# A change to a kernel

A Trainium2 kernel in Tile. Each change is traced through the code before it is run; then its result is given, and at the end why.

## The inputs

From the reference program:

~~~python
D_MODEL = 1024
BATCH = 1
SEQ = 512
DEPTH = 2
MIX_WIDTH = 2 * D_MODEL
N_GROUPS = 4
GROUP_WIDTH = MIX_WIDTH // N_GROUPS
N_IN_SPLITS = 10
IN_WIDTH = N_IN_SPLITS * GROUP_WIDTH
EPS = 1e-6
S5_CH = 16
S5_GROUPS = GROUP_WIDTH // S5_CH
S5_STATE = 64
S5_DT_MIN = 1e-3
S5_DT_MAX = 1e-1
DA_HEADS = 4
DA_HEAD_DIM = GROUP_WIDTH // DA_HEADS // 2
DA_V_DIM = 2 * DA_HEAD_DIM
ROPE_THETA = 500000.0
ROPE_DIMS = DA_HEAD_DIM // 4
Q_BLOCK = 128
LRU_BLOCKS = 8
LRU_BLOCK_DIM = GROUP_WIDTH // LRU_BLOCKS
LRU_C = 8.0
CONV_WIDTH = 4
MEM_TOKENS = 256
MEM_HEADS = 4
MEM_HEAD_DIM = GROUP_WIDTH // MEM_HEADS
kernel_name = "hymba_s5_diffattn_rglru_memory"
F32 = jnp.float32
~~~

The reference program's inputs, by name, type and shape:

~~~text
x: float32 [1, 512, 1024]
mem: float32 [1, 256, 1024]
positions: int32 [1, 512]
norm_g: float32 [2, 1024]
w_in: float32 [2, 1024, 5120]
w_out: float32 [2, 2048, 1024]
s5_lambda_re: float32 [2, 32, 64]
s5_lambda_im: float32 [2, 32, 64]
s5_log_dt: float32 [2, 32]
s5_b_re: float32 [2, 32, 64, 16]
s5_b_im: float32 [2, 32, 64, 16]
s5_c_re: float32 [2, 32, 16, 64]
s5_c_im: float32 [2, 32, 16, 64]
s5_d: float32 [2, 32, 16]
s5_w_glu: float32 [2, 512, 1024]
da_lambda_q1: float32 [2, 64]
da_lambda_k1: float32 [2, 64]
da_lambda_q2: float32 [2, 64]
da_lambda_k2: float32 [2, 64]
da_subln_g: float32 [2, 128]
lru_conv_w: float32 [2, 4, 512]
lru_conv_b: float32 [2, 512]
lru_w_a: float32 [2, 8, 64, 64]
lru_b_a: float32 [2, 512]
lru_w_x: float32 [2, 8, 64, 64]
lru_b_x: float32 [2, 512]
lru_lambda: float32 [2, 512]
mem_norm_g: float32 [2, 1024]
w_mem_kv: float32 [2, 1024, 1024]
final_norm_g: float32 [1024]
~~~

## The kernel

This version passes the check below. Parts that the changes do not touch are left out, as marked.

~~~python
import math
from contextlib import ExitStack
import numpy as np
import concourse.bass as bass
import concourse.tile as tile
from concourse import mybir
from concourse._compat import with_exitstack
F32 = mybir.dt.float32
F32R = mybir.dt.float32r
BF16 = mybir.dt.bfloat16
I32 = mybir.dt.int32
AF = mybir.ActivationFunctionType
ALU = mybir.AluOpType
AX = mybir.AxisListType
P = 128
D = 1024
L = 512
NT = L // P
DEPTH = 2
GW = 512
EPS = 1e-6
MEMT = 256
T = 4
NC = L // T
ROPE_THETA = 500000.0
ORDER = ["q v k kv cx au cg bg mq ag mg gl oAM0 oAM1 oBC0 oBC1".split(),
         "q k cx v kv au mq bg mg ag cg gl oAM0 oAM1 oBC0 oBC1".split()]
C_ID, C_DM, C_IF, C_KEEP, C_CM, C_END = 0, 128, 144, 152, 152, 280
def shape_constants():
    c = np.zeros((P, C_END), np.float32)
    c[:, C_ID:C_ID + 128] = np.eye(P)
    dm = np.zeros((2, T, 16, 16), np.float32)
    dm[:, 0] = np.eye(16)
    c[:, C_DM:C_DM + 16] = dm.reshape(P, 16)
    q, k = np.arange(P)[:, None], np.arange(P)[None, :]
    c[:, C_CM:C_CM + 128] = np.where(k > q, np.float32(-1e30), np.float32(0))
    c[:, C_IF:C_IF + 8] = (np.float32(ROPE_THETA)
                           ** (-np.arange(0, 16, 2, dtype=np.float32) / np.float32(16)))[None]
    return c
MEM_AHEAD = 2
BD_AHEAD = 3
S5P_AT = 2
D_MEM = (3, 2, 1)
D_S5 = (1, 1, 2, 2, 1, 2)
D_AT = 2
class Streams:
    def __init__(self):
        self.now = 0
        self.hook = lambda: None
        self.live = {}
    def start(self, name, gen):
        self.live[name] = [gen, self.now]
    def step(self, name):
        s = self.live[name]
        try:
            d = next(s[0])
            s[1] = self.now + (1 if d is None else d)
        except StopIteration:
            del self.live[name]
    def tick(self):
        self.now += 1
        self.hook()
        for name in list(self.live):
            if name in self.live and self.live[name][1] <= self.now:
                self.step(name)
    def join(self, *names):
        while any(n in self.live for n in names):
            self.tick()
@with_exitstack
def tile_kernel(ctx: ExitStack, tc: tile.TileContext, A, out):
    nc = tc.nc
    V, S, G, PE = nc.vector, nc.scalar, nc.gpsimd, nc.tensor
    const = ctx.enter_context(tc.tile_pool(name="const", bufs=1))
    wpool = ctx.enter_context(tc.tile_pool(name="wpool", bufs=2))
    big = ctx.enter_context(tc.tile_pool(name="big", bufs=14))
    mid = ctx.enter_context(tc.tile_pool(name="mid", bufs=4))
    sm2 = ctx.enter_context(tc.tile_pool(name="sm2", bufs=10))
    tiny = ctx.enter_context(tc.tile_pool(name="tiny", bufs=2))
    ps = ctx.enter_context(tc.tile_pool(name="ps", bufs=1, space=bass.MemoryType.PSUM))
    uid = [0]
    def nm(s):
        uid[0] += 1
        return f"{s}_{uid[0]}"
    def b8(shape, name, dtype=F32):
        return big.tile(shape, dtype, tag="b8", name=nm(name))
    def b4(shape, name, dtype=F32):
        return mid.tile(shape, dtype, tag="b4", name=nm(name))
    def b2(shape, name, dtype=F32):
        return sm2.tile(shape, dtype, tag="b2", name=nm(name))
    def ti(n, name):
        return tiny.tile([P, n], F32, tag=name, name=nm(name))
    def acc(shape=(P, 512)):
        return ps.tile(list(shape), F32, tag="acc", bufs=4, name=nm("acc"))
    def sc2(shape):
        return ps.tile(list(shape), F32, tag="sc", bufs=1, name=nm("sc"))
    def tp(shape=(P, 4, 128)):
        return ps.tile(list(shape), F32, tag="tp", bufs=2, name=nm("tp"))
    def ms(shape):
        return ps.tile(list(shape), F32, tag="tp", bufs=2, name=nm("ms"))
# ... lines 100 to 104 left out
    NRAW, NHI, NLO = 2, 3, 3
    def w_dma(upto):
        while loaded[0] < min(upto, len(pieces)):
            w_load(loaded[0])
            loaded[0] += 1
    def w_load(i):
        src = pieces[i]
        raw = wpool.tile([P, 1024], F32, tag="raw", bufs=NRAW, name=nm("raw"))
        if len(src.shape) == 3:
            nc.sync.dma_start(out=raw.rearrange("p (a b) -> p a b", a=src.shape[1]), in_=src)
        else:
            dst = raw.rearrange("p (a b c) -> p a b c", a=src.shape[1], b=src.shape[2])
            for j in range(src.shape[2]):
                nc.sync.dma_start(out=dst[:, :, j], in_=src[:, :, j])
        wbuf[i] = raw
    def w_split(i, pool_):
        while split[pool_] < min(i + 1, len(pieces)):
            j = split[pool_]
            split[pool_] += 1
            if pool_ == "hi":
                hi = wpool.tile([P, 1024], F32R, tag="whi", bufs=NHI, name=nm("whi"))
                S.copy(hi, wbuf[j])
                wbuf[j] = (wbuf[j], hi)
            else:
                w_split(j, "hi")
                raw, hi = wbuf[j]
                lo = wpool.tile([P, 1024], F32R, tag="wlo", bufs=NLO, name=nm("wlo"))
# ... lines 132 to 134 left out
    def w_use(i):
        w_split(i + NHI - 1, "hi")
        w_split(i + NLO - 1, "lo")
        return wbuf.pop(i)
    xr = A["x"].rearrange("o (t p) d -> p (o t) d", p=P)
    xd = ctx.enter_context(tc.tile_pool(name="xd", bufs=1, space=bass.MemoryType.DRAM)).tile([L, D], F32, tag="xd", name="xd")
    xdr = xd.rearrange("(t p) d -> p t d", p=P)
    xt = {}
    def new_x():
        xt[0] = b8([P, 2, D], "x")
        xt[1] = b8([P, 2, D], "x")
    def xs(t):
        return xt[t // 2][:, t % 2, :]
    new_x()
    cst = const.tile([P, C_KEEP], F32, tag="cst", name="cst")
    grow = b4([1, D], "grow")
    one = b2([1, P], "one")
    V.memset(one, 1.0)
    def kview(w):
        return w.rearrange("(k p) c -> p k c", p=P)
    w_in, w_out = A["w_in"], A["w_out"]
    plan = []
    COL = {n: i * GW for i, n in enumerate(["au", "ag", "q", "k", "v", "bg", "cx", "cg", "mq", "mg"])}
    def add(l, n, u, ps_):
        plan.append((l, n, u, list(range(len(pieces), len(pieces) + len(ps_)))))
        pieces.extend(ps_)
    def cm_pieces(w, c0):
        v = kview(w[:, c0:c0 + 256])
        return [v[:, 0:4], v[:, 4:8]]
    def tm_pieces(w, c0):
        v = kview(w[:, c0:c0 + 512])
        return [v[:, 2 * i:2 * i + 2] for i in range(v.shape[1] // 2)]
    for l in range(DEPTH):
        for n in ORDER[l]:
            if n == "kv":
                for u in range(2):
                    add(l, "mk", u, cm_pieces(A["w_mem_kv"][l], 256 * u))
                add(l, "mv", 0, tm_pieces(A["w_mem_kv"][l], 512))
            elif n == "gl":
                w = A["s5_w_glu"][l].rearrange("(k p) (s c) -> p k s c", p=P, s=2)
                for u in range(2):
                    add(l, "gl", u, [w[:, 2 * i:2 * i + 2, :, 256 * u:256 * u + 256] for i in range(2)])
            elif n[0] == "o":
                ps_ = []
                for g in n[1:3]:
                    r0 = 512 * "ABCM".index(g)
                    ps_ += tm_pieces(w_out[l, r0:r0 + 512], 512 * int(n[3]))
                add(l, "o", n[1:], ps_)
            elif n in ("q", "k", "v", "au"):
                add(l, n, 0, tm_pieces(w_in[l], COL[n]))
            else:
                for u in range(2):
                    add(l, n, u, cm_pieces(w_in[l], COL[n] + 256 * u))
    eps_t = const.tile([P, 1], F32, tag="eps", name="eps")
    V.memset(eps_t, EPS)
    sq0 = ti(1, "sq0")
    S.activation(sq0, eps_t, AF.Sqrt)
    posi = const.tile([P, NT], I32, tag="posi", name="posi")
    nc.sync.dma_start(out=xs(0), in_=xr[:, 0, :])
    S.dma_start(out=grow, in_=A["norm_g"][0:1, :])
    ident = cst[:, C_ID:C_ID + 128]
    nc.sync.dma_start(out=cst[:, C_ID:C_KEEP], in_=A["consts"][:, C_ID:C_KEEP])
    for t in range(1, NT):
# ... lines 198 to 200 left out
    for half in range(2):
        PE.matmul(gnp[:, half], one, grow[:, 512 * half:512 * half + 512], start=True, stop=True)
    gnb = gnp.rearrange("p a b -> p (a b)")
    nc.sync.dma_start(out=posi, in_=A["positions"].rearrange("o (t p) -> p (o t)", p=P))
# ... lines 205 to 220 left out
    for i, n in enumerate(["da_lambda_q1", "da_lambda_k1", "da_lambda_q2", "da_lambda_k2"]):
        nc.sync.dma_start(out=dal[:, i], in_=A[n].partition_broadcast(P))
    def rstd_of(src, width, junk):
        ss = ti(1, "ss")
        S.activation(junk, src, AF.Square, accum_out=ss)
        sd = ti(1, "sd")
        S.activation(sd, ss, AF.Sqrt, scale=1.0 / width, bias=eps_t)
        r = ti(1, "rstd")
        V.reciprocal(r, sd)
        return r
    def norm_h(t):
        h = b4([P, D], "h")
        r = rstd_of(xs(t), D, h)
        scale_h(h, t, r)
        return h
    def scale_h(h, t, r):
        for half in range(2):
            c = slice(512 * half, 512 * half + 512)
            V.scalar_tensor_tensor(out=h[:, c], in0=xs(t)[:, c], scalar=r, in1=cur["gnb"][:, c], op0=ALU.mult, op1=ALU.mult)
    lastins = {}
    def transpose_split(h, hi, lo, c0):
        for half in range(2):
            pt = tp()
            for k in range(4):
                kk = half * 4 + k
                lastins["pe"] = PE.transpose(pt[:, k, :], h[:, kk * 128:(kk + 1) * 128], ident)
            dh = hi[half][:, :, c0:c0 + 128]
            lastins["act"] = S.copy(dh, pt)
            lastins["dve"] = V.tensor_tensor(out=lo[half][:, :, c0:c0 + 128], in0=pt, in1=dh, op=ALU.subtract)
    cur = {"gnb": gnb}
    def new_hT():
        cur["hi"] = [b8([P, 4, L], "hThi", F32R), b8([P, 4, L], "hThi", F32R)]
        cur["lo"] = [b8([P, 4, L], "hTlo", F32R), b8([P, 4, L], "hTlo", F32R)]
# ... lines 254 to 266 left out
    pv = const.tile([P, DEPTH, 81], F32, tag="pv", name="pv")
    S.copy(pv, pvp)
    lre, lim = pv[:, :, 0:16], pv[:, :, 16:32]
    def c32(name, n=16):
        return const.tile([P, DEPTH, n], F32, tag=name, name=name)
    def tt(o, a, b, op):
        V.tensor_tensor(out=o, in0=a, in1=b, op=op)
# ... lines 274 to 279 left out
    dsum = const.tile([P, 2, DEPTH], F32, tag="dsum", name="dsum")
# ... lines 281 to 288 left out
    S.activation(e4, e4, AF.Exp, scale=-1.0)
    ang = b2([P, 64], "ang")
    posf = const.tile([P, NT], F32, tag="posf", name="posf")
# ... lines 292 to 296 left out
    MAGIC = 12582912.0
# ... lines 298 to 311 left out
    sn = const.tile([P, 64], F32, tag="sn", name="sn")
    cs = const.tile([P, 64], F32, tag="cs", name="cs")
    S.activation(sn, ang, AF.Sin)
    S.activation(cs, ang, AF.Sin, scale=0.5)
# ... lines 316 to 321 left out
    apr = const.tile([P, DEPTH, 16, 5], F32, tag="apr", name="apr")
    api = const.tile([P, DEPTH, 16, 5], F32, tag="api", name="api")
# ... lines 324 to 327 left out
    apr2 = const.tile([P, 32, 4], F32, tag="apr2", name="apr2")
    api2 = const.tile([P, 32, 4], F32, tag="api2", name="api2")
    nlam = const.tile([P, DEPTH], F32, tag="nlam", name="nlam")
    sbg = const.tile([P, DEPTH], F32, tag="sbg", name="sbg")
    hb = c32("hb", 8)
    def params():
# ... lines 334 to 337 left out
        def cmul(o, a, b):
            tt(tA, apr[:, :, :, a], apr[:, :, :, b], ALU.mult)
            tt(tB, api[:, :, :, a], api[:, :, :, b], ALU.mult)
            tt(apr[:, :, :, o], tA, tB, ALU.subtract)
            tt(tA, apr[:, :, :, a], api[:, :, :, b], ALU.mult)
            tt(tB, api[:, :, :, a], apr[:, :, :, b], ALU.mult)
            tt(api[:, :, :, o], tA, tB, ALU.add)
# ... lines 345 to 352 left out
        def dbl(co, so, ci, si):
            tt(tA, si, si, ALU.mult)
            V.scalar_tensor_tensor(out=tB, in0=si, scalar=2.0, in1=ci, op0=ALU.mult, op1=ALU.mult)
            V.tensor_scalar(out=co, in0=tA, scalar1=-2.0, scalar2=1.0, op0=ALU.mult, op1=ALU.add)
            V.tensor_copy(so, tB)
# ... lines 358 to 364 left out
        V.reciprocal(rden, rden)
        V.tensor_scalar(out=nr, in0=apr[:, :, :, 1], scalar1=1.0, scalar2=None, op0=ALU.subtract)
        tt(tA, nr, lre, ALU.mult)
        tt(tB, ni, lim, ALU.mult)
# ... lines 369 to 371 left out
        tt(tB, nr, lim, ALU.mult)
        tt(tA, tA, tB, ALU.subtract)
        tt(f_im, tA, rden, ALU.mult)
        yield
        yield
        tt(nlam, dsum[:, 1, :], dsum[:, 0, :], ALU.subtract)
        LAM_INIT = [0.8 - 0.6 * math.exp(-0.3 * l) for l in range(DEPTH)]
        for l in range(DEPTH):
            V.tensor_scalar(out=nlam[:, l:l + 1], in0=nlam[:, l:l + 1], scalar1=-LAM_INIT[l], scalar2=None, op0=ALU.add)
        for l in range(DEPTH):
            V.tensor_scalar(out=sbg[:, l:l + 1], in0=pv[:, l, 32:33], scalar1=0.5 * (1.0 - LAM_INIT[l]), scalar2=None, op0=ALU.mult)
        V.tensor_scalar(out=z4, in0=e4, scalar1=2.0, scalar2=None, op0=ALU.add)
        V.reciprocal(z4, z4)
        tt(z4, z4, e4, ALU.mult)
        tt(zz, z4, z4, ALU.mult)
        V.tensor_scalar(out=pl, in0=zz, scalar1=2.0 / 17, scalar2=2.0 / 15, op0=ALU.mult, op1=ALU.add)
        for n in (13, 11, 9, 7, 5, 3, 1):
            if n in (11, 5):
                yield
            tt(pl, pl, zz, ALU.mult)
            V.tensor_scalar(out=pl, in0=pl, scalar1=2.0 / n, scalar2=None, op0=ALU.add)
        tt(pl, pl, z4, ALU.mult)
        V.tensor_scalar(out=cpos, in0=llam, scalar1=-1.0, scalar2=0.0, op0=ALU.mult, op1=ALU.max)
        tt(cpos, cpos, pl, ALU.add)
        V.tensor_scalar(out=hb, in0=pv[:, :, 53:61], scalar1=0.5, scalar2=None, op0=ALU.mult)
        V.tensor_scalar(out=cneg, in0=cpos, scalar1=-4.0, scalar2=None, op0=ALU.mult)
        V.tensor_scalar(out=cpos, in0=cpos, scalar1=4.0, scalar2=None, op0=ALU.mult)
    idb = const.tile([P, P], BF16, tag="idb", name="idb")
    cmb = const.tile([P, P], BF16, tag="cmb", name="cmb")
    V.tensor_copy(idb, ident)
    V.tensor_copy(cmb, cmk)
    nsum = const.tile([P, NT], F32, tag="nsum", name="nsum")
    mrs = const.tile([P, 2], F32, tag="mrs", name="mrs")
    WT = [const.tile([P, 4, 2, 64], F32, tag=f"WT{i}", name=f"WT{i}") for i in range(2)]
    VV = [const.tile([P, 4, 2, T, 16], F32, tag=f"VV{i}", name=f"VV{i}") for i in range(2)]
    MT = const.tile([P, 2, T, 4, 16], F32, tag="MT", name="MT")
    for t_ in WT + VV + [MT]:
        G.memset(t_, 0.0)
    late.close()
    def cm_block(rhs, nk, evac, ids, ncol=L):
        hi, lo = rhs
        a = [acc(), acc()]
        nh = nk // 2
        for hf, pid in enumerate(ids):
            whi, wlo = (w.rearrange("p (k c) -> p k c", k=nh) for w in w_use(pid))
            for j in range(2):
                c = slice(j * 128, (j + 1) * 128)
                i = 0
                for kk in range(nh):
                    k = hf * nh + kk
                    for w, h in ((whi, hi), (whi, lo), (wlo, hi)):
                        PE.matmul(a[j][:, :ncol], w[:, kk, c], h(k), start=(hf == 0 and i == 0),
                                  stop=(hf == 1 and i == 3 * nh - 1))
                        i += 1
                if hf == 1:
                    evac(j, a[j])
                yield
    def tm_block(lhs, evac, ids, tiles=NT, late=False):
        hi, lo = lhs
        a = [acc() for _ in range(tiles)]
        np_ = len(ids)
        wv = {}
        def mm(p, t):
            whi, wlo = wv[p]
            for kk in range(2):
                k = 2 * p + kk
                for i, (h, w) in enumerate(((hi, whi), (hi, wlo), (lo, whi))):
                    PE.matmul(a[t], h(k, t), w[:, kk, :], start=(p == 0 and kk == 0 and i == 0),
                              stop=(p == np_ - 1 and kk == 1 and i == 2))
            if p == np_ - 1:
                evac(t, a[t])
        def take(p):
            wv[p] = [w.rearrange("p (k c) -> p k c", k=2) for w in w_use(ids[p])]
        for p in range(np_ - 2 if late else np_):
            take(p)
            for t in range(tiles):
                mm(p, t)
                if t % 2 == 1:
                    yield
        if late:
            take(np_ - 2)
            take(np_ - 1)
            for t in range(tiles):
                mm(np_ - 2, t)
                mm(np_ - 1, t)
                yield
    def h_cm():
        hi, lo = cur["hi"], cur["lo"]
        return (lambda k: hi[k // 4][:, k % 4, :]), (lambda k: lo[k // 4][:, k % 4, :])
    def h_tm():
        hi, lo = cur["hi"], cur["lo"]
        return ((lambda k, t: hi[k // 4][:, k % 4, t * 128:(t + 1) * 128]),
                (lambda k, t: lo[k // 4][:, k % 4, t * 128:(t + 1) * 128]))
    def h_au():
        hi = [a.rearrange("p k (c s) -> p k s c", s=T) for a in cur["hi"]]
        lo = [a.rearrange("p k (c s) -> p k s c", s=T) for a in cur["lo"]]
        return ((lambda k, t: hi[k // 4][:, k % 4, t, :]), (lambda k, t: lo[k // 4][:, k % 4, t, :]))
    def qk_evac(dst):
        def f(t, a):
            z = b2([P, 8, 64], "qz")
            S.copy(z, a.rearrange("p (m d) -> p m d", d=64))
            z12 = z[:, :, 0:16].rearrange("p m (s f) -> p m s f", f=8)
            ca = rcos[:, t, :].unsqueeze(1).unsqueeze(1).to_broadcast([P, 8, 2, 8])
            sa = rsin[:, t, :].unsqueeze(1).unsqueeze(1).to_broadcast([P, 8, 2, 8])
            rab = b2([P, 2, 8, 2, 8], "rab")
            ra, rb = rab[:, 0], rab[:, 1]
            tt(ra, z12, ca, ALU.mult)
            tt(rb, z12, sa, ALU.mult)
            tt(z12[:, :, 0, :], ra[:, :, 0, :], rb[:, :, 1, :], ALU.subtract)
            tt(z12[:, :, 1, :], ra[:, :, 1, :], rb[:, :, 0, :], ALU.add)
            pend.append((dst, t, z, st.now))
        return f
    pend = []
    def flush_qk():
        while pend and st.now - pend[0][3] >= 2:
            dst, t, z, _ = pend.pop(0)
            pt = tp()
            for j in range(4):
                PE.transpose(pt[:, j, :], z[:, 2 * j:2 * j + 2, :].rearrange("p m d -> p (m d)"), ident)
            ts = slice(t * 128, (t + 1) * 128)
            if len(dst) == 1:
                S.copy(dst[0][:, :, ts], pt)
            else:
                for m in range(2):
                    own, oth = slice(m * 64, m * 64 + 64), slice(64 - m * 64, 128 - m * 64)
                    S.copy(dst[m][own, :, ts], pt[own])
                    tt(dst[m][oth, :, ts], pt[own], dst[m][own, :, ts], ALU.subtract)
    st.hook = flush_qk
    def attention(l, R):
# ... lines 501 to 505 left out
        oss = const.tile([P, 16], F32, tag="oss", name=nm("oss"))
# ... lines 507 to 511 left out
        def q_parts(i):
            qi = qT[:, :, i * 128:(i + 1) * 128]
            qh = b4([P, 2, 4, 128], "qh", F32R)
            ql = b4([P, 2, 4, 128], "ql", F32R)
            for m in range(2):
                own, oth = slice(m * 64, m * 64 + 64), slice(64 - m * 64, 128 - m * 64)
                S.copy(qh[own, m], qi[own])
                S.copy(qh[oth, m], qi[own])
                tt(ql[own, m], qi[own], qh[own, m], ALU.subtract)
                tt(ql[oth, m], qi[own], qh[own, m], ALU.subtract)
            qs_[i] = (qh, ql)
        def scores(n):
            i, h = items[n]
            N = (i + 1) * 128
            M = max(N, 256)
# ... lines 527 to 550 left out
        def ptrans(n):
            i, h = items[n]
            e, rc, _ = live[n]
            pt = tp()
            for j in range(i + 1):
                PE.transpose(pt[:, j, :], e[:, 0, j * 128:(j + 1) * 128], ident)
            pT = b2([P, 4, 128], "pT")
            S.copy(pT[:, :i + 1, :], pt[:, :i + 1, :])
            live[n] = (None, rc, pT)
        def av(n):
            i, h = items[n]
            _, rc, pT = live.pop(n)
            a = ms((P, 128))
            for j in range(i + 1):
                PE.matmul(a, pT[:, j, :], v[:, j, h * 128:(h + 1) * 128], start=(j == 0), stop=(j == i))
            S.activation(o[:, h, i * 128:(i + 1) * 128], a, AF.Copy, scale=rc[:, 0:1])
            jk = b2([P, 128], "jk")
            S.activation(jk, a, AF.Square, scale=rc[:, 0:1], accum_out=oss[:, i * 4 + h:i * 4 + h + 1])
# ... lines 569 to 576 left out
    def attention_fin(l, R):
        o, oss, gate = R["o"], R["oss"], R["bg"]
        sd = const.tile([P, 16], F32, tag="osd", name=nm("osd"))
        S.activation(sd, oss, AF.Sqrt, scale=1.0 / 128, bias=eps_t)
        rs = const.tile([P, 16], F32, tag="ors", name=nm("ors"))
# ... lines 582 to 592 left out
    def gate_evac(g, u):
        def f(j, a):
            th = b2([P, L], "th")
            S.activation(th, a, AF.Tanh, scale=0.5)
            V.scalar_tensor_tensor(out=g[:, 2 * u + j, :], in0=th, scalar=1.0, in1=a, op0=ALU.add, op1=ALU.mult)
        return f
    def lru(l, R):
        while "par" in st.live:
            yield
        bd = R["bd"]
        xc = R["xc"]
        r_ = b8([P, 4, L], "lr")
        i_ = b8([P, 4, L], "li")
        for c in range(4):
            xh = b2([P, L], "xh", F32R)
            xl = b2([P, L], "xl", F32R)
            S.copy(xh, xc[:, c, :])
            tt(xl, xc[:, c, :], xh, ALU.subtract)
            for w, dst in enumerate((r_, i_)):
                p_ = tp((P, L))
                bh, bl = bd[w]
                PE.matmul(p_, bh[:, c, :], xh, start=True, stop=False)
                PE.matmul(p_, bh[:, c, :], xl, start=False, stop=False)
                PE.matmul(p_, bl[:, c, :], xh, start=False, stop=True)
                S.activation(dst[:, c, :], p_, AF.Tanh, scale=0.5, bias=hb[:, l, 4 * w + c:4 * w + c + 1])
            yield
        for c in range(4):
            V.scalar_tensor_tensor(out=xc[:, c, :], in0=i_[:, c, :], scalar=1.0, in1=xc[:, c, :], op0=ALU.add, op1=ALU.mult)
            S.activation(i_[:, c, :], r_[:, c, :], AF.Tanh, scale=cpos[:, l, c:c + 1], bias=cpos[:, l, c:c + 1])
        yield
        for c in range(4):
            S.activation(r_[:, c, :], r_[:, c, :], AF.Exp, scale=cneg[:, l, c:c + 1], bias=cneg[:, l, c:c + 1])
            a2 = b2([P, L], "a2")
            S.activation(a2, r_[:, c, :], AF.Square)
            V.scalar_tensor_tensor(out=i_[:, c, :], in0=a2, scalar=1.0, in1=i_[:, c, :], op0=ALU.add, op1=ALU.mult)
            yield
        S.activation(i_.rearrange("p c t -> p (c t)"), i_.rearrange("p c t -> p (c t)"), AF.Sqrt)
        yield
        for c in range(4):
            tt(xc[:, c, :], xc[:, c, :], i_[:, c, :], ALU.mult)
            V.tensor_tensor_scan(out=i_[:, c, :], data0=r_[:, c, :], data1=xc[:, c, :], initial=0.0, op0=ALU.mult, op1=ALU.add)
            yield
        R["yc"] = i_
    def gated(y, g, scale, c):
        V.scalar_tensor_tensor(out=g[:, c, :], in0=y[:, c, :], scalar=scale, in1=g[:, c, :], op0=ALU.mult, op1=ALU.mult)
    def mem_prep(l, R):
        mt = [b4([P, D], "mt"), b4([P, D], "mt")]
        for t in range(2):
            nc.sync.dma_start(out=mt[t], in_=A["mem"].rearrange("o (t p) d -> p (o t) d", p=P)[:, t, :])
        mg = b4([P, D], "mg")
        S.dma_start(out=mg, in_=A["mem_norm_g"][l, :].partition_broadcast(P))
        R["mt"], R["mgb"] = mt, mg
    def mem_norm(l, R):
# ... lines 646 to 661 left out
        R["mhi"], R["mlo"] = mhi, mlo
    def split_evac(hi, lo, a):
        S.copy(hi, a)
        tt(lo, a, hi, ALU.subtract)
    def mem_attention(l, R):
# ... lines 667 to 671 left out
        for h in range(4):
            s = sc2((P, NT, MEMT))
            for t in range(NT):
                ts = slice(t * 128, (t + 1) * 128)
                for i, (q, k) in enumerate(((qmh, kmh), (qmh, kml), (qml, kmh))):
                    PE.matmul(s[:, t, :], q[:, h, ts], k[:, h, :], start=(i == 0), stop=(i == 2))
            mx = ti(4, "mmx")
            V.tensor_reduce(out=mx, in_=s, op=ALU.max, axis=AX.X)
            nmx = ti(4, "mnx")
            V.tensor_scalar(out=nmx, in0=mx, scalar1=-scale, scalar2=None, op0=ALU.mult)
            e = b4([P, NT, MEMT], "me")
            sm = ti(4, "msm")
            for t in range(NT):
                S.activation(e[:, t, :], s[:, t, :], AF.Exp, bias=nmx[:, t:t + 1], scale=scale, accum_out=sm[:, t:t + 1])
            rc = ti(4, "mrc")
            V.reciprocal(rc, sm)
            for t in range(NT):
                S.activation(e[:, t, :], e[:, t, :], AF.Copy, scale=rc[:, t:t + 1])
            yield D_MEM[0]
            pT = b8([P, 2, 2, L], "mpT", F32R)
            for mb in range(2):
                pt = tp()
                for t in range(NT):
                    PE.transpose(pt[:, t, :], e[:, t, mb * 128:(mb + 1) * 128], ident)
                split_evac(pT[:, 0, mb], pT[:, 1, mb], pt.rearrange("p t q -> p (t q)"))
            yield D_MEM[1]
            y = tp((P, L))
            i = 0
            for mb in range(2):
                for v_, j in ((vmh, 0), (vmh, 1), (vml, 0)):
                    PE.matmul(y, v_[:, mb, h * 128:(h + 1) * 128], pT[:, j, mb, :], start=(i == 0), stop=(i == 5))
                    i += 1
            V.scalar_tensor_tensor(out=gate[:, h, :], in0=y, scalar=0.5, in1=gate[:, h, :], op0=ALU.mult, op1=ALU.mult)
            yield D_MEM[2]
    def s5_load(l, R):
        B = [b2([P, 32, 16], "B") for _ in range(2)]
        Cw = b2([P, 4, 2, 64], "Cw")
        for i, n in enumerate(("s5_b_re", "s5_b_im")):
            src = A[n][l].rearrange("g p h -> p g h")
            nc.sync.dma_start(out=B[0][i * 64:(i + 1) * 64], in_=src)
            nc.sync.dma_start(out=B[1][64 - i * 64:128 - i * 64], in_=src)
        for i, n in enumerate(("s5_c_re", "s5_c_im")):
            nc.sync.dma_start(out=Cw[:, :, i], in_=A[n][l].rearrange("(b g) h p -> (g h) b p", b=4))
        R["B"], R["Cw"] = B, Cw
    bbx = const.tile([P, 32, 16], F32, tag="bbx", name="bbx")
    cs_ = const.tile([P, 32, 16], F32, tag="cs_", name="cs_")
    cc_ = const.tile([P, 2, 16, 16], F32, tag="cc_", name="cc_")
    tab0 = const.tile([P, 2, 16, 16], F32, tag="tab0", name="tab0")
    tab1 = const.tile([P, 2, 16, 8], F32, tag="tab1", name="tab1")
    def bc(ap, axis, shape):
        return ap.unsqueeze(axis).to_broadcast(shape)
    def s5_params(l, R):
        while "par" in st.live:
            yield
        B, Cw = R["B"], R["Cw"]
        f2 = b2([P, 2, 32], "f2")
        f2_re, f2_im = f2[:, 0], f2[:, 1]
        for dst, src in ((apr2, apr), (api2, api), (f2_re, f_re), (f2_im, f_im)):
            for half in range(2):
                for g in range(2):
                    oh, ih = slice(half * 64, (half + 1) * 64), slice(g * 64, (g + 1) * 64)
                    if len(src.shape) == 4:
                        S.copy(dst[oh].rearrange("p (q g) d -> p q g d", g=2)[:, :, g], src[ih, l, :, 0:4])
                    else:
                        S.copy(dst[oh].rearrange("p (q g) -> p q g", g=2)[:, :, g], src[ih, l])
            yield
        t1 = b2([P, 32, 16], "t1")
        t2 = b2([P, 32, 16], "t2")
        fr = bc(f2_re, 2, [P, 32, 16])
        fi = bc(f2_im, 2, [P, 32, 16])
        V.tensor_scalar(out=B[1][0:64], in0=B[1][0:64], scalar1=-1.0, scalar2=None, op0=ALU.mult)
        tt(t1, B[0], fr, ALU.mult)
        tt(t2, B[1], fi, ALU.mult)
        yield
        tt(bbx, t1, t2, ALU.add)
        yield
        pc = tp((P, 4, 128))
        for b in range(4):
            PE.transpose(pc[:, b], Cw[:, b].rearrange("p i c -> p (i c)"), ident)
        for i in range(2):
            hs = slice(i * 64, (i + 1) * 64)
            S.activation(cs_[hs].rearrange("p (b g) h -> p b (g h)", b=4), pc[hs], AF.Copy, scale=1.0 if i == 0 else -1.0)
        for i in range(2):
            for g in range(2):
                S.copy(cc_[g * 64:(g + 1) * 64, i], cs_[i * 64:(i + 1) * 64].rearrange("p (q g) h -> p q g h", g=2)[:, :, g])
        yield
        cn, sn_ = ph_c[:, l, :], ph_s[:, l, :]
        for tab, size in ((tab0, 16), (tab1, 8)):
# ... lines 760 to 762 left out
            while n < size:
                cb, sb = bc(cn, 2, [P, 16, n]), bc(sn_, 2, [P, 16, n])
                u1, u2 = t1[:, 0:16, :n], t2[:, 0:16, :n]
                tt(u1, tab[:, 0, :, 0:n], cb, ALU.mult)
                tt(u2, tab[:, 1, :, 0:n], sb, ALU.mult)
                tt(tab[:, 0, :, n:2 * n], u1, u2, ALU.subtract)
                tt(u1, tab[:, 1, :, 0:n], cb, ALU.mult)
                tt(u2, tab[:, 0, :, 0:n], sb, ALU.mult)
                tt(tab[:, 1, :, n:2 * n], u1, u2, ALU.add)
                n *= 2
                c2, s2, q2 = ti(16, "cn"), ti(16, "sn"), ti(16, "q2")
                tt(q2, sn_, sn_, ALU.mult)
                V.scalar_tensor_tensor(out=s2, in0=sn_, scalar=2.0, in1=cn, op0=ALU.mult, op1=ALU.mult)
                V.tensor_scalar(out=c2, in0=q2, scalar1=-2.0, scalar2=1.0, op0=ALU.mult, op1=ALU.add)
                cn, sn_ = c2, s2
                yield
    def au_evac(au):
        def f(s, a):
            S.copy(au[:, :, :, T - 1 - s, :].rearrange("p q g h -> p (q g) h"), a.rearrange("p (a h) -> p a h", h=16))
        return f
    def s5(l, R):
        au = R["au"]
        U = b8([P, 16, NC], "U")
        for f in range(4):
            pt = tp()
            for j in range(4):
                q = 4 * f + j
                PE.transpose(pt[:, j, :], au[:, q].rearrange("p g r h -> p (g r h)"), ident)
            S.copy(U[:, 4 * f:4 * f + 4, :], pt)
            yield
        yg = b8([P, T, 16, 2, 16], "yg")
        xp = [b2([P, 4, NC], f"xp{i}") for i in range(2)]
        for i in range(2):
            V.memset(xp[i][:, :, 0], 0.0)
        def w_rows(f):
            sh = [P, 8, T, 16]
            gs8 = slice(8 * f, 8 * f + 8)
            t1 = b2(sh, "wt1")
            t2 = b2(sh, "wt2")
            tt(t1, bc(apr2[:, gs8], 3, sh), bc(bbx[:, gs8], 2, sh), ALU.mult)
            bby = tiny.tile([P, 8, 16], F32, tag="bby", bufs=1, name=nm("bby"))
            for i in range(2):
                hs, ot = slice(i * 64, i * 64 + 64), slice(64 - i * 64, 128 - i * 64)
                S.activation(bby[hs], bbx[ot, gs8], AF.Copy, scale=-1.0 if i == 0 else 1.0)
            tt(t2, bc(api2[:, gs8], 3, sh), bc(bby, 2, sh), ALU.mult)
            tt(t1, t1, t2, ALU.add)
            return t1.rearrange("p (q g) d h -> p q (g d h)", g=2)
        def w_turn(f, wd):
            pt = tp()
            for j in range(4):
                PE.transpose(pt[:, j, :], wd[:, j], ident)
            pk = ms((P, 4, 2, 16))
            for j in range(4):
                PE.matmul(pk[:, j].rearrange("p g h -> p (g h)"), wd[:, j],
                          cs_[:, 8 * f + 2 * j:8 * f + 2 * j + 2, :].rearrange("p g h -> p (g h)"), start=True, stop=True)
            for i in range(2):
                for g in range(2):
                    hs = slice(g * 64, (g + 1) * 64)
                    S.copy(WT[i][hs, :, g, :], pt[hs, :, i * 64:(i + 1) * 64])
            kq = tiny.tile([P, 4, 16], F32, tag="kq", bufs=1, name=nm("kq"))
            tt(kq, bc(pv[:, l, 65 + 4 * f:69 + 4 * f], 2, [P, 4, 16]), bc(cst[:, C_DM:C_DM + 16], 1, [P, 4, 16]), ALU.mult)
            for g in range(2):
                hs = slice(g * 64, (g + 1) * 64)
                tt(kq[hs], pk[hs, :, g], kq[hs], ALU.add)
            return kq
        def kernel_rows(kq):
            for t in range(T):
                n = 16 * (t + 1)
                for g in range(2):
                    G.dma_start(out=MT[g * 64 + 64 - n:g * 64 + 64, g, t], in_=kq[g * 64:g * 64 + n])
        def c_weights(f):
            qs = slice(4 * f, 4 * f + 4)
            sh = [P, 4, T, 16]
            t1 = b2(sh, "wt1")
            t2 = b2(sh, "wt2")
            a_r = bc(apr[:, l, qs, 1:5], 3, sh)
            a_i = bc(api[:, l, qs, 1:5], 3, sh)
            c_r = bc(cc_[:, 0, qs], 2, sh)
            c_i = bc(cc_[:, 1, qs], 2, sh)
            for dst, x1, x2, op in ((VV[0], a_r, a_i, ALU.add), (VV[1], a_i, a_r, ALU.subtract)):
                tt(t1, x1, c_r, ALU.mult)
                tt(t2, x2, c_i, ALU.mult)
                for g in range(2):
                    hs = slice(g * 64, (g + 1) * 64)
                    tt(dst[hs, :, g], t1[hs], t2[hs], op)
        def states(f):
            B = sc2((P, 2, 4, NC))
            for j in range(4):
                for i in range(2):
                    PE.matmul(B[:, i, j, :], WT[i][:, j].rearrange("p g c -> p (g c)"), U[:, 4 * f + j, :], start=True, stop=True)
            return B
        def outputs(f):
            y = tp()
            for j in range(4):
                PE.matmul(y[:, j, :], U[:, 4 * f + j, :], MT[:, :, :, j, :], start=True, stop=False)
                for i in range(2):
                    PE.matmul(y[:, j, :], xp[i][:, j, :], VV[i][:, j].rearrange("p g t h -> p (g t h)"),
                              start=False, stop=(i == 1))
            S.copy(yg[:, :, 4 * f:4 * f + 4].rearrange("p t q g h -> p t (q g) h"),
                   y.rearrange("p q (g t h) -> p t (q g) h", g=2, t=T))
        def turned(f, B):
            qs = slice(4 * f, 4 * f + 4)
            u = b2([P, 4, NC], "u")
            tcq = b2([P, 4, NC], "tcq")
            tsq = b2([P, 4, NC], "tsq")
            s4 = [P, 4, 8, 16]
            v4 = [a.rearrange("p q (a b) -> p q a b", b=16) for a in (u, tcq, tsq)]
            f0 = [bc(tab0[:, i, qs], 2, s4) for i in range(2)]
            f1 = [bc(tab1[:, i, qs], 3, s4) for i in range(2)]
            tt(v4[1], f0[0], f1[0], ALU.mult)
            tt(v4[0], f0[1], f1[1], ALU.mult)
            tt(tcq, tcq, u, ALU.subtract)
            tt(v4[2], f0[1], f1[0], ALU.mult)
            tt(v4[0], f0[0], f1[1], ALU.mult)
            tt(tsq, tsq, u, ALU.add)
            xr_ = [b2([P, 4, NC], f"xr{i}") for i in range(2)]
            tt(xr_[0], B[:, 0], tcq, ALU.mult)
            tt(u, B[:, 1], tsq, ALU.mult)
            tt(xr_[0], xr_[0], u, ALU.add)
            tt(xr_[1], B[:, 1], tcq, ALU.mult)
            tt(u, B[:, 0], tsq, ALU.mult)
            tt(xr_[1], xr_[1], u, ALU.subtract)
            return xr_, u, tcq, tsq
        def scans(f, xr_):
            for j in range(4):
                dec = mag4[:, l, 4 * f + j:4 * f + j + 1].to_broadcast([P, NC])
                for i in range(2):
                    V.tensor_tensor_scan(out=xr_[i][:, j, :], data0=dec, data1=xr_[i][:, j, :], initial=0.0,
                                         op0=ALU.mult, op1=ALU.add)
        def turned_back(xr_, u, tcq, tsq):
            m = NC - 1
            tcm, tsm, v = tcq[:, :, :m], tsq[:, :, :m], u[:, :, :m]
            xm = [a[:, :, :m] for a in xr_]
            xo = [a[:, :, 1:] for a in xp]
            tt(xo[0], xm[0], tcm, ALU.mult)
            tt(v, xm[1], tsm, ALU.mult)
            tt(xo[0], xo[0], v, ALU.subtract)
            tt(xo[1], xm[0], tsm, ALU.mult)
            tt(v, xm[1], tcm, ALU.mult)
            V.scalar_tensor_tensor(out=xo[1], in0=xo[1], scalar=-1.0, in1=v, op0=ALU.mult, op1=ALU.subtract)
        wd = w_rows(0)
        yield D_S5[0]
        kq = w_turn(0, wd)
        yield D_S5[1]
        for f in range(4):
            B = states(f)
            if f:
                outputs(f - 1)
            kernel_rows(kq)
            x_ = turned(f, B)
            yield D_S5[2]
            scans(f, x_[0])
            if f < 3:
                wd = w_rows(f + 1)
                turned_back(*x_)
                yield D_S5[3]
                c_weights(f)
            else:
                c_weights(f)
                turned_back(*x_)
                yield D_S5[3]
            yield D_S5[4]
            if f < 3:
                kq = w_turn(f + 1, wd)
                yield D_S5[5]
        outputs(3)
        yield
        yhi = b8([P, 4, L], "yhi", F32R)
        ylo = b8([P, 4, L], "ylo", F32R)
        ygf = yg.rearrange("p t q g h -> p t (q g h)")
        for c in range(4):
            pt = tp()
            for t in range(T):
                PE.transpose(pt[:, t, :], ygf[:, t, c * 128:(c + 1) * 128], ident)
            yf = b2([P, NC, T], "yf")
            S.activation(yf.rearrange("p c t -> p t c"), pt, AF.Gelu_apprx_tanh)
            yff = yf.rearrange("p c t -> p (c t)")
            S.copy(yhi[:, c, :], yff)
            tt(ylo[:, c, :], yff, yhi[:, c, :], ALU.subtract)
            if c == 3:
                S.activation(ti(1, "sq0"), yff[:, 0:1], AF.Exp)
            yield
        R["yhi"], R["ylo"] = yhi, ylo
    def split_mixed(m, R, key):
        hi = b8([P, 4, L], "mxh", F32R)
        lo = b8([P, 4, L], "mxl", F32R)
        R[key] = (hi, lo)
        for c in range(4):
            S.copy(hi[:, c, :], m[:, c, :])
            tt(lo[:, c, :], m[:, c, :], hi[:, c, :], ALU.subtract)
            yield
    def run(gen):
        for _ in gen:
            st.tick()
    Rl = [dict() for _ in range(DEPTH)]
    def run_split(g, R):
        for _ in split_mixed(R[{"A": "ag", "B": "bg", "C": "cg", "M": "mg"}[g]], R, g):
            pass
    def lru_load(l, R):
# ... lines 962 to 964 left out
        for w, n in enumerate(("lru_w_a", "lru_w_x")):
            src = A[n][l].rearrange("(c b) i j -> b i c j", b=2)
            for b in range(2):
                G.dma_start(out=bd[w][b * 64:(b + 1) * 64, :, b * 64:(b + 1) * 64], in_=src[b])
        R["bd"] = []
        for w in range(2):
            bh = b2([P, 4, 128], "bh", F32R)
            bl = b2([P, 4, 128], "bl", F32R)
            S.copy(bh, bd[w])
            tt(bl, bd[w], bh, ALU.subtract)
            R["bd"].append((bh, bl))
    def glu_evac(R):
        def f(j, a):
            R["glu"].append(a)
        return f
    def s5p_start(l):
        s5_load(l, Rl[l])
        st.start("s5p", s5_params(l, Rl[l]))
    st.start("par", params())
    s5p_start(0)
    for pi, (l, n, u, ids) in enumerate(plan):
        R = Rl[l]
        if any(p[0] == l and p[1] == "mk" for p in plan[pi:pi + MEM_AHEAD]) and "memn" not in R:
            R["memn"] = True
            if l == 0:
                mem_prep(l, R)
# ... lines 991 to 993 left out
        if n in ("q", "k"):
            R[n + "T"] = [b8([P, 4, L], "qT")] if n == "q" else [b8([P, 4, L], "kT", F32R) for _ in range(2)]
            run(tm_block(h_tm(), qk_evac(R[n + "T"]), ids))
        elif n == "v":
            vt = R["v"] = b8([P, NT, 512], "v")
            def v_evac(t, a, vt=vt):
                S.copy(vt[:, t, :], a)
            run(tm_block(h_tm(), v_evac, ids))
        elif n == "cx":
            if u == 0:
                R["xc"] = b8([P, 4, L], "xc")
            xct = R["xc"]
            def cx_evac(j, a, u=u, xct=xct, l=l):
                c = 2 * u + j
                cx = b2([P, L], "cx")
                S.copy(cx, a)
                def tap(i):
                    return pv[:, l, 33 + 4 * i + c:34 + 4 * i + c]
                S.activation(xct[:, c, :], a, AF.Identity, scale=tap(3), bias=pv[:, l, 49 + c:50 + c])
                for i in range(3):
                    V.scalar_tensor_tensor(out=xct[:, c, 3 - i:], in0=cx[:, :L - 3 + i], scalar=tap(i), in1=xct[:, c, 3 - i:],
                                           op0=ALU.mult, op1=ALU.add)
            run(cm_block(h_cm(), 8, cx_evac, ids))
            if u == 1:
                st.start("lru", lru(l, R))
        elif n == "au":
            R["au"] = b8([P, 16, 2, T, 16], "au")
            run(tm_block(h_au(), au_evac(R["au"]), ids))
            def s5_all(l=l, R=R):
                while "s5p" in st.live:
                    yield
                yield from s5(l, R)
            st.start("s5", s5_all())
        elif n in ("ag", "bg", "cg", "mg"):
            if u == 0:
                R[n] = b8([P, 4, L], n)
            run(cm_block(h_cm(), 8, gate_evac(R[n], u), ids))
            if u == 1:
                if n == "cg":
                    def cfin(l=l, R=R):
                        while "lru" in st.live:
                            yield
                        for c in range(4):
                            gated(R["yc"], R["cg"], 0.25, c)
                            yield
                    st.start("cfin", cfin())
                elif n == "mg":
                    st.start("mem", mem_attention(l, R))
                elif n == "bg":
                    def bfin(l=l, R=R):
                        while "attn" in st.live:
                            yield
                        yield from attention_fin(l, R)
                    st.start("bfin", bfin())
        elif n == "mk":
            if u == 0:
                st.join("memn")
                R["kv"] = [b8([P, 2048], "kv", F32R) for _ in range(2)]
            kvt = R["kv"]
            mhi, mlo = R["mhi"], R["mlo"]
            def mk_evac(j, a, u=u, kvt=kvt):
                split_evac(*(x[:, (2 * u + j) * 256:(2 * u + j + 1) * 256] for x in kvt), a[:, :256])
            run(cm_block(((lambda k, m=mhi: m[:, k, :]), (lambda k, m=mlo: m[:, k, :])), 8, mk_evac, ids, ncol=MEMT))
        elif n == "mv":
            kvt = R["kv"]
            mhi, mlo = R["mhi"], R["mlo"]
            def mv_evac(t, a, kvt=kvt):
                split_evac(*(x[:, 1024 + t * 512:1024 + (t + 1) * 512] for x in kvt), a)
            run(tm_block(((lambda k, t, m=mhi: m[:, k, t * 128:(t + 1) * 128]),
                          (lambda k, t, m=mlo: m[:, k, t * 128:(t + 1) * 128])), mv_evac, ids, tiles=2))
        elif n == "mq":
            if u == 0:
                R["qm"] = [b8([P, 4, L], "qm", F32R) for _ in range(2)]
            qmt = R["qm"]
            def mq_evac(j, a, u=u, qmt=qmt):
                split_evac(*(x[:, 2 * u + j, :] for x in qmt), a)
# ... lines 1070 to 1096 left out
        if n == "o":
# ... lines 1098 to 1113 left out
                def nextsplit(R=R, gs=ORDER[l][-2][1:3]):
                    for g in gs:
                        while any(w in st.live for w in waits[g]):
                            yield
                        yield from split_mixed(R[tile_of[g]], R, g)
# ... lines 1119 to 1133 left out
            hs = {}
            def o_evac(t, a, half=half, last=last, l=l, hs=hs):
                x_ = [xs(t)[:, 0:512], xs(t)[:, 512:1024]]
                xc_ = x_[half]
# ... lines 1138 to 1167 left out
_INS = ["x", "mem", "positions", "norm_g", "w_in", "w_out",
# ... lines 1169 to 1172 left out
def kernel(**inputs):
# ... lines 1174 to 1177 left out
    for name in _INS:
        a = np.ascontiguousarray(inputs[name])
        arrays[f"in_{name}_dram"] = a
        aps[name] = nc.dram_tensor(f"in_{name}_dram", a.shape, mybir.dt.from_np(a.dtype), kind="ExternalInput").ap()
    c = shape_constants()
    arrays["in_consts_dram"] = c
    aps["consts"] = nc.dram_tensor("in_consts_dram", c.shape, F32, kind="ExternalInput").ap()
    o = nc.dram_tensor("out_0_dram", (1, L, D), F32, kind="ExternalOutput").ap()
# ... lines 1186 to 1190 left out
~~~

## The check

Each version is built for the chip and then run in the instruction-level simulator with its race detector on. The run must end, and the outputs must be finite and agree with the reference within bounds. A version can fail by a data race, a semaphore race, a deadlock, NaN or inf, wrong values, a read of memory that it has not written, or a refusal by the build. The simulator fills memory that was never written with NaN and refuses most reads of bytes that still belong to an earlier tile. Tile gives a tile its slot at its first write; tiles of one tag take their slots in the order in which the code first writes them, while other ready work may be reordered; a deadlock over slots is found when the kernel is built.

## Change 1, to the kernel above

~~~diff
--- before.py
+++ after.py
@@ -42,6 +42,8 @@
 S5P_AT = 2
 D_MEM = (3, 2, 1)
 D_S5 = (1, 1, 2, 2, 1, 2)
+D_U = 4
+D_YL = 4
 D_AT = 2
 class Streams:
     def __init__(self):
@@ -180,7 +182,7 @@
                     r0 = 512 * "ABCM".index(g)
                     ps_ += tm_pieces(w_out[l, r0:r0 + 512], 512 * int(n[3]))
                 add(l, "o", n[1:], ps_)
-            elif n in ("q", "k", "v", "au"):
+            elif n in ("q", "k", "v"):
                 add(l, n, 0, tm_pieces(w_in[l], COL[n]))
             else:
                 for u in range(2):
@@ -462,10 +464,6 @@
         hi, lo = cur["hi"], cur["lo"]
         return ((lambda k, t: hi[k // 4][:, k % 4, t * 128:(t + 1) * 128]),
                 (lambda k, t: lo[k // 4][:, k % 4, t * 128:(t + 1) * 128]))
-    def h_au():
-        hi = [a.rearrange("p k (c s) -> p k s c", s=T) for a in cur["hi"]]
-        lo = [a.rearrange("p k (c s) -> p k s c", s=T) for a in cur["lo"]]
-        return ((lambda k, t: hi[k // 4][:, k % 4, t, :]), (lambda k, t: lo[k // 4][:, k % 4, t, :]))
     def qk_evac(dst):
         def f(t, a):
             z = b2([P, 8, 64], "qz")
@@ -713,6 +711,7 @@
         for i, n in enumerate(("s5_c_re", "s5_c_im")):
             nc.sync.dma_start(out=Cw[:, :, i], in_=A[n][l].rearrange("(b g) h p -> (g h) b p", b=4))
         R["B"], R["Cw"] = B, Cw
+    s5dram = ctx.enter_context(tc.tile_pool(name="s5dram", bufs=2, space=bass.MemoryType.DRAM))
     bbx = const.tile([P, 32, 16], F32, tag="bbx", name="bbx")
     cs_ = const.tile([P, 32, 16], F32, tag="cs_", name="cs_")
     cc_ = const.tile([P, 2, 16, 16], F32, tag="cc_", name="cc_")
@@ -776,21 +775,24 @@
                 V.tensor_scalar(out=c2, in0=q2, scalar1=-2.0, scalar2=1.0, op0=ALU.mult, op1=ALU.add)
                 cn, sn_ = c2, s2
                 yield
-    def au_evac(au):
-        def f(s, a):
-            S.copy(au[:, :, :, T - 1 - s, :].rearrange("p q g h -> p (q g) h"), a.rearrange("p (a h) -> p a h", h=16))
+    def au_evac(R, u):
+        def f(j, a):
+            c = 2 * u + j
+            ac = R["au"][:, c]
+            S.copy(ac, a.rearrange("p (c r) -> p r c", r=T))
+            G.dma_start(out=R["aud"][c * P:(c + 1) * P], in_=ac)
         return f
     def s5(l, R):
-        au = R["au"]
         U = b8([P, 16, NC], "U")
-        for f in range(4):
-            pt = tp()
-            for j in range(4):
-                q = 4 * f + j
-                PE.transpose(pt[:, j, :], au[:, q].rearrange("p g r h -> p (g r h)"), ident)
-            S.copy(U[:, 4 * f:4 * f + 4, :], pt)
-            yield
-        yg = b8([P, T, 16, 2, 16], "yg")
+        src = R["aud"].rearrange("(q g h) s c -> g s h q c", q=16, g=2)
+        for g in range(2):
+            for r in range(T):
+                k = g * 64 + r * 16
+                G.dma_start(out=U[k:k + 16], in_=src[g, T - 1 - r])
+        yg = b8([P, 4, 4, NC], "yg")
+        yhi = b8([P, 4, L], "yhi", F32R)
+        ylo = b8([P, 4, L], "ylo", F32R)
+        yield D_U
         xp = [b2([P, 4, NC], f"xp{i}") for i in range(2)]
         for i in range(2):
             V.memset(xp[i][:, :, 0], 0.0)
@@ -854,12 +856,25 @@
         def outputs(f):
             y = tp()
             for j in range(4):
-                PE.matmul(y[:, j, :], U[:, 4 * f + j, :], MT[:, :, :, j, :], start=True, stop=False)
+                PE.matmul(y[:, j, :], MT[:, :, :, j, :].rearrange("p g t h -> p t g h"), U[:, 4 * f + j, :], start=True, stop=False)
                 for i in range(2):
-                    PE.matmul(y[:, j, :], xp[i][:, j, :], VV[i][:, j].rearrange("p g t h -> p (g t h)"),
+                    PE.matmul(y[:, j, :], VV[i][:, j].rearrange("p g t h -> p t g h"), xp[i][:, j, :],
                               start=False, stop=(i == 1))
-            S.copy(yg[:, :, 4 * f:4 * f + 4].rearrange("p t q g h -> p t (q g) h"),
-                   y.rearrange("p q (g t h) -> p t (q g) h", g=2, t=T))
+            S.copy(yg[:, f], y)
+            yd = s5dram.tile([4, 32, T, NC], F32, tag="yd", name=nm("yd"))
+            for t in range(T):
+                G.dma_start(out=yd[:, :, t].rearrange("j k c -> k j c"), in_=yg[32 * t:32 * t + 32, f])
+            yl = b2([P, T, NC], "yl")
+            G.dma_start(out=yl, in_=yd.rearrange("j k t c -> (j k) t c"))
+            return yl
+        def gelu(f, yl):
+            yf = b2([P, NC, T], "yf")
+            S.activation(yf.rearrange("p c t -> p t c"), yl, AF.Gelu_apprx_tanh)
+            yff = yf.rearrange("p c t -> p (c t)")
+            S.copy(yhi[:, f, :], yff)
+            tt(ylo[:, f, :], yff, yhi[:, f, :], ALU.subtract)
+            if f == 3:
+                S.activation(ti(1, "sq0"), yff[:, 0:1], AF.Exp)
         def turned(f, B):
             qs = slice(4 * f, 4 * f + 4)
             u = b2([P, 4, NC], "u")
@@ -904,10 +919,11 @@
         yield D_S5[0]
         kq = w_turn(0, wd)
         yield D_S5[1]
+        yl = None
         for f in range(4):
             B = states(f)
             if f:
-                outputs(f - 1)
+                yl = outputs(f - 1)
             kernel_rows(kq)
             x_ = turned(f, B)
             yield D_S5[2]
@@ -921,27 +937,16 @@
                 c_weights(f)
                 turned_back(*x_)
                 yield D_S5[3]
+            if f:
+                gelu(f - 1, yl)
             yield D_S5[4]
             if f < 3:
                 kq = w_turn(f + 1, wd)
                 yield D_S5[5]
-        outputs(3)
-        yield
-        yhi = b8([P, 4, L], "yhi", F32R)
-        ylo = b8([P, 4, L], "ylo", F32R)
-        ygf = yg.rearrange("p t q g h -> p t (q g h)")
-        for c in range(4):
-            pt = tp()
-            for t in range(T):
-                PE.transpose(pt[:, t, :], ygf[:, t, c * 128:(c + 1) * 128], ident)
-            yf = b2([P, NC, T], "yf")
-            S.activation(yf.rearrange("p c t -> p t c"), pt, AF.Gelu_apprx_tanh)
-            yff = yf.rearrange("p c t -> p (c t)")
-            S.copy(yhi[:, c, :], yff)
-            tt(ylo[:, c, :], yff, yhi[:, c, :], ALU.subtract)
-            if c == 3:
-                S.activation(ti(1, "sq0"), yff[:, 0:1], AF.Exp)
-            yield
+        yl = outputs(3)
+        yield D_YL
+        gelu(3, yl)
+        yield
         R["yhi"], R["ylo"] = yhi, ylo
     def split_mixed(m, R, key):
         hi = b8([P, 4, L], "mxh", F32R)
@@ -1017,8 +1022,12 @@
             if u == 1:
                 st.start("lru", lru(l, R))
         elif n == "au":
-            R["au"] = b8([P, 16, 2, T, 16], "au")
-            run(tm_block(h_au(), au_evac(R["au"]), ids))
+            if u == 0:
+                R["au"] = b8([P, 4, T, NC], "au")
+                R["aud"] = s5dram.tile([GW, T, NC], F32, tag="aud", name=nm("aud"))
+            run(cm_block(h_cm(), 8, au_evac(R, u), ids))
+            if u == 0:
+                continue
             def s5_all(l=l, R=R):
                 while "s5p" in st.live:
                     yield
~~~

### Trace

1. The hunks in order.
 - Constants `D_U = 4`, `D_YL = 4`.
 - Plan: `au` moves from one `tm_pieces` entry to two `cm_pieces` entries.
 - `h_au` is removed.
 - A DRAM pool `s5dram`, bufs=2, is added with tags `aud` and `yd`.
 - `au_evac` writes `R["au"][:, c]` and sends it to `aud`.
 - `s5` loads U with eight `G.dma_start`; yg is reshaped; yhi and ylo are declared early.
 - `outputs` swaps matmul operands, then goes yg -> yd -> yl (tag b2).
 - `gelu(f, yl)` is new, and is called at f=1..3 and at the end.
 - The main loop runs `cm_block` for both halves, with `continue` at u=0.

2. au layout. `cm_block` gives [128 channels, 512 tokens], with token = 4c+s. `a.rearrange("p (c r) -> p r c", r=T)` matches `R["au"][:, c]`, [P,4,128]. Halves u=0,1 and j=0,1 fill c=0..3, hence all 512 rows of `aud`. In the load, "(q g h) s c -> g s h q c" gives h=16; `src[g, T - 1 - r]` is [16,16,128], as is `U[k:k+16]`. For g=0,r=0: k=0, s=3; for g=1,r=3: k=112, s=0. The old U had row (g r h) with r=T-1-s. Equal, and all 128 rows are covered.

3. Output layout. Stationary `MT[:, :, :, j, :]` as p t g h has 4*2*16=128 columns; moving U has 128. So y's partition is 32t+16g+h and its free index is the chunk. VV against xp contracts the same partitions. MT strides 64, 256, 1 make three free dims, which fit the operand form of step/count pairs that the Trainium skill's SBUF page gives. y is [P,4,128] fp32, one bank; each j closes its group before the next opens.

4. Return path. `yd[:, :, t]` as k j c is [32,4,128], from `yg[32*t:32*t+32, f]`. Reading as (j k) t c puts channel 32j+16g+h on the partition, which is chunk f. `gelu` writes yf as p t c, then `yhi[:, f, :]`. Values match the old transposes. Is the yd read ordered after its four writes? yd is a pool tile, so Tile puts a semaphore wait there; the same holds for aud. Four calls write all of yd.

5. G queue. For f=1: yd writes, yl load, then `kernel_rows(kq)`. The yd writes need y(0), which needs MT(0), loaded earlier. No cycle. MT(1) overwrites only after `outputs(0)` has read it.

6. b2 (10 slots). At `w_rows(2)`: xp 2, yl 1, u/tcq/tsq/xr 5, wt1, wt2 = 10. A pT from attention would be an eleventh, but `turned_back` needs no new slot, is ready, and frees five. Closed.

7. b8 (14 slots). Previously yhi and ylo were first written after `outputs(3)`, when U was dead. Now `gelu(0)` writes them inside f=1, so U, yg, yhi, ylo are held together until `outputs(3)`. Does that still fit? Layer 1 order is `... kv au mq bg mg ag cg`. Ticks from the end of au: mq 0-8, bg 8-16, mg 16-24, ag 24-32, cg 32-40, each block giving 4 yields per half.

8. s5 steps, if s5p is done: load at 1, w_rows 5, w_turn 6, f=0 at 7, f=1 at 14, f=2 at 21, f=3 at 28, `outputs(3)` at 33. `gelu(0)` falls at 14+2+2=18. mem starts after mg at 24: scores at 25, then `yield D_MEM[0]`=3, so mpT and its two `tp()` tiles come at 28, after `outputs(2)` in the same tick.

9. Tiles at tick 26, where ag is first written: hT 4 (ag and cg still read it), kv 2, qm 2, bg, yc (waiting for cg), mg, U, yg, yhi, ylo = 15 before any correction. Recounting: 4+2+2=8, bg 9, yc 10, mg 11, U 12, yg 13, yhi 14, ylo 15. So the limit is met one tile earlier, at mg or ylo, whichever is first written last near tick 18; ag is then the sixteenth. Attention's tiles are left out of this sum.

10. Does the same count contradict the passing code? There, without yhi and ylo, the sum with ag is 14: it fits. mpT at 28 is the fifteenth, and waits. ag has its slot, so its acc banks drain; the four acc slots then take all of cg's matmuls (two halves, two each) without an evacuation, and hT's four slots come free. That resolves it, consistent with passing.

11. After the change, mg or ag waits for a slot. What can free one? hT needs ag's and cg's matmuls. With ag's evacuation stuck, its four accumulators occupy all of `tag="acc", bufs=4`, so cg cannot start and hT stays. yc is freed by cfin, after cg. kv and qm are held by mem. U and yg are freed only by `outputs(3)`, which needs `y = tp()`.

12. Can `outputs(3)` get a tp slot? If mg is the stuck tile, mem's scores still run (they need qm, kv and sc), and its two `pt = tp()` are written at code tick 28, before tick 33. Both wait for `split_evac` into mpT, a b8 tile first written after mg and ag. bufs=2 for tp, so y has none, and tag order also puts y behind both. Cycle: ag -> U or yg -> `outputs(3)` -> tp -> mpT -> ag.

13. Layer 0: mem starts after mg, about tick 40 after au, past `outputs(3)` at 33. A late ag there waits for s5, which needs no held tp. It closes.

14. Other changes: `continue` at u=0 skips the partly hidden tail of the loop body once, and the u=1 pass runs it. Parts of mem_attention and attention are left out; a hidden wait there could move step 8's ticks.

15. The layouts agree and the DRAM round trips are ordered. The fault met first is slot pressure: two more b8 tiles held across f=1..3 in layer 1, closing a cycle through tp and acc, which should be found at build as a deadlock. The uncertainty is the unseen lines behind the timing.

Verdict before the run: it deadlocks (chance of passing: 35 in 100).

### Result

The version was refused by the build.

~~~text
AssertionError: matmul: the stationary operand (lhsT) lowers to [[512, 128], [64, 4], [256, 2], [1, 16]], which must be a [K, M] pattern with exactly one free dimension (got 4 dims including the partition dim); slice or rearrange lhsT so its free dims merge (the compiler back end: "RHS AP can only have one free dimension")
  line 58, in step: d = next(s[0])
  line 1034, in s5_all: yield from s5(l, R)
  line 926, in s5: yl = outputs(f - 1)
  line 859, in outputs: PE.matmul(y[:, j, :], MT[:, :, :, j, :].rearrange("p g t h -> p t g h"), U[:, 4 * f + j, :], start=True, stop=False)
~~~

## Trying a fix

The build refuses the first matmul of `outputs(0)`, reached at f=1. A stationary operand may have one free dimension. `MT` is [P, 2, T, 4, 16]: the partition row is 512, g steps 256, t 64, j 16 and h 1. The change's view "p t g h" therefore lowers to [64, 4], [256, 2], [1, 16], which cannot merge: h runs 16 while g steps 256. The old code had this pattern on the moving side; swapping the operands set the fault off. `VV` carries the same slip: its steps become 16, 64, 1 in t, g, h order. The repair must store the 128 columns of each j contiguously as t, g, h. Reordering only the view cannot do that for `MT`, where j lies between t and h, so both layouts and their writers change.

~~~diff
--- before.py
+++ after.py
@@ -406,6 +406,6 @@
     mrs = const.tile([P, 2], F32, tag="mrs", name="mrs")
     WT = [const.tile([P, 4, 2, 64], F32, tag=f"WT{i}", name=f"WT{i}") for i in range(2)]
-    VV = [const.tile([P, 4, 2, T, 16], F32, tag=f"VV{i}", name=f"VV{i}") for i in range(2)]
-    MT = const.tile([P, 2, T, 4, 16], F32, tag="MT", name="MT")
+    VV = [const.tile([P, 4, T, 2, 16], F32, tag=f"VV{i}", name=f"VV{i}") for i in range(2)]
+    MT = const.tile([P, 4, T, 2, 16], F32, tag="MT", name="MT")
     for t_ in WT + VV + [MT]:
         G.memset(t_, 0.0)
@@ -832,5 +832,5 @@
                 n = 16 * (t + 1)
                 for g in range(2):
-                    G.dma_start(out=MT[g * 64 + 64 - n:g * 64 + 64, g, t], in_=kq[g * 64:g * 64 + n])
+                    G.dma_start(out=MT[g * 64 + 64 - n:g * 64 + 64, :, t, g, :], in_=kq[g * 64:g * 64 + n])
         def c_weights(f):
             qs = slice(4 * f, 4 * f + 4)
@@ -847,5 +847,5 @@
                 for g in range(2):
                     hs = slice(g * 64, (g + 1) * 64)
-                    tt(dst[hs, :, g], t1[hs], t2[hs], op)
+                    tt(dst[hs, :, :, g, :], t1[hs], t2[hs], op)
         def states(f):
             B = sc2((P, 2, 4, NC))
@@ -857,7 +857,7 @@
             y = tp()
             for j in range(4):
-                PE.matmul(y[:, j, :], MT[:, :, :, j, :].rearrange("p g t h -> p t g h"), U[:, 4 * f + j, :], start=True, stop=False)
+                PE.matmul(y[:, j, :], MT[:, j].rearrange("p t g h -> p (t g h)"), U[:, 4 * f + j, :], start=True, stop=False)
                 for i in range(2):
-                    PE.matmul(y[:, j, :], VV[i][:, j].rearrange("p g t h -> p t g h"), xp[i][:, j, :],
+                    PE.matmul(y[:, j, :], VV[i][:, j].rearrange("p t g h -> p (t g h)"), xp[i][:, j, :],
                               start=False, stop=(i == 1))
             S.copy(yg[:, f], y)
~~~

Each stationary slice is now one run of 128 elements, in the order that `yd` expects, and the writers still deliver [rows, 4, 16] and [64, 4, T, 16], so the values should agree. The space is unchanged. The risk is what the refusal hid: `yhi` and `ylo` live across f=1 to 3, and the b8 count of layer 1 may exceed 14 and close a cycle through `tp`. That count rests partly on left-out lines, so the chance is about even. Chance of passing: 52 in 100.

The patched version deadlocked.

~~~text
DeadlockException: Deadlock detected!
Tile acc_1335_7022 (needed by I-7030, InstMatmult from kernel.py::425) is waiting for a slot of tag 'acc' of pool 'ps' (bufs=4); all of that tag's slots are held by acc_1289_6730, acc_1290_6731, acc_1312_6876, acc_1313_6877.
Tile mg_1288_6729 (needed by I-6822, InstTensorScalarPtr from kernel.py::595) is waiting for a slot of tag 'b8' of pool 'big' (bufs=14); all of that tag's slots are held by U_1155_6074, bg_1219_6372, hThi_782_4278, hThi_783_4279, hTlo_784_4280, hTlo_785_4281, kv_975_5343, kv_976_5344, li_940_5128, qm_1137_6019, qm_1138_6020, yg_1156_6083, yhi_1157_6084, ylo_1158_6085.
Tile whi_1352_7115 (needed by I-7116, InstTensorCopy from kernel.py::128) is waiting for a slot of tag 'whi' of pool 'wpool' (bufs=3); all of that tag's slots are held by whi_1314_6878, whi_1326_6963, whi_1337_7024.
[cut]
~~~

### A second try, on top of the first

The refusal of the stationary operand is gone, and the slot deadlock that it hid now shows. Steps 7 to 12 of the trace reach it; the message's holders settle the count at `mg`: four hT, kv 2, qm 2, `bg`, li, U, `yg`, `yhi` and `ylo`, all 14 b8 slots. U waits for `outputs(3)`, likely behind mem's `tp` tiles whose `mpT` comes after `mg`. The cut message does not show that link. acc_1335 shows the blocked accumulators. The cause is `gelu(f - 1, yl)` writing `yhi` and `ylo` while U lives. Dropping only `yg` would leave 13 and stop at `ag`, so two slots must go. The region `yg[:, f]` is dead once its `yd` writes end: it can hold the gelu result, and the split can wait until after `outputs(3)`, as before the change.

~~~diff
--- before.py
+++ after.py
@@ -869,9 +869,6 @@
             return yl
         def gelu(f, yl):
-            yf = b2([P, NC, T], "yf")
-            S.activation(yf.rearrange("p c t -> p t c"), yl, AF.Gelu_apprx_tanh)
-            yff = yf.rearrange("p c t -> p (c t)")
-            S.copy(yhi[:, f, :], yff)
-            tt(ylo[:, f, :], yff, yhi[:, f, :], ALU.subtract)
+            yff = yg[:, f].rearrange("p j c -> p (j c)")
+            S.activation(yff.rearrange("p (c t) -> p t c", t=T), yl, AF.Gelu_apprx_tanh)
             if f == 3:
                 S.activation(ti(1, "sq0"), yff[:, 0:1], AF.Exp)
@@ -947,4 +944,8 @@
         yield D_YL
         gelu(3, yl)
+        for c in range(4):
+            yff = yg[:, c].rearrange("p j c -> p (j c)")
+            S.copy(yhi[:, c, :], yff)
+            tt(ylo[:, c, :], yff, yhi[:, c, :], ALU.subtract)
         yield
         R["yhi"], R["ylo"] = yhi, ylo
~~~

At `mg` the named holders fall to 12, so `mg` and `ag` take slots 13 and 14; `cg`'s matmuls can then fill the four accumulators and free hT for `mpT`, `cg`, `yhi` and `ylo`. Gelu overwrites `yg[:, f]` after the `yd` reads, and b2 loses `yf`. The risk is that `yhi` now comes a few ticks later than in the passing kernel, and that the cut message or left-out lines hold another cycle. Chance of passing: 70 in 100.

The patched version passed the check.

The pass confirms both repairs together for the check; the patched version was not run on a chip. The patches cure both faults and keep the operand swap, the DRAM round trips and the early `gelu`. Given up is the early split of the first three chunks. The second patch was run only on top of the first, and the role of `tp` and `mpT` in the cycle remains an inference. The first try's sentence "The old code had this pattern on the moving side" is not exact: there `MT` was read in g, t, h order, with steps 256, 64, 1, and `VV` was one run of 128. Its "must store the 128 columns of each j contiguously as t, g, h" is also stricter than the message: the free dimensions need only merge into one, and another column order would do if the reads of `yg` followed it.

## Why change 1 failed

Two rules decide. The stationary operand must merge into one free dimension, which the message states; before the change `MT` and `VV` were moving operands. A tile's slot is held from its first write to its last use, so a tile first written earlier adds to the count there. Before the change `yhi` and `ylo` came after `outputs(3)`, whose matmuls are the last readers of `U`.

On a chip. The build refuses this version, so no program exists and nothing reaches a chip.

The trace in hindsight. Step 3 had the deciding numbers and drew the wrong conclusion: "MT strides 64, 256, 1 make three free dims, which fit the operand form of step/count pairs". It took the general operand form of the Trainium skill's SBUF page as sufficient for a stationary operand. The printed code was a warning: `WT[i][:, j].rearrange("p g c -> p (g c)")`, `wd[:, j]` and `w[:, kk, c]` each have one free dimension.

Steps 7 to 12 forecast a slot deadlock. The refusal hid it, and the run after the first patch bore it out: `mg` was the tile that waited, a candidate in both step 9 and step 11, and the b8 holders were those of step 9 without `mg`. Attention's tiles, left out of that sum, were not among them. The path through `tp` and `mpT` in step 12 is not shown by the message. Step 6's b2 tally left out the four `bh`/`bl` tiles of `lru_load` without showing them free; no run reported a b2 wait in the printed lines. Step 15 is false where it says "The fault met first is slot pressure": the build met the stationary operand first.

To carry over. When a change swaps matmul operands, compute the steps of the new lhsT from the tile's declared shape and check that its free dimensions merge into one. A multi-dimensional view that was accepted as the moving operand does not show that it is accepted as the stationary one. A refusal while the code is being traced does not clear the faults found later in the build, so finish the slot count as well.
